# A change to a kernel

A Trainium2 kernel in Tile. Each change is traced through the code before it is run; then its result is given, and at the end why.

## The inputs

From the reference program:

~~~python
D_MODEL = 1024
BATCH = 1
SEQ = 512
DEPTH = 1
LN_EPS = 1e-5
RMS_EPS = 1e-6
GLA_HEADS = 4
GLA_DK = D_MODEL // 2
GLA_DV = D_MODEL
GLA_HK = GLA_DK // GLA_HEADS
GLA_HV = GLA_DV // GLA_HEADS
GLA_GATE_RANK = 16
GLA_TAU = 16.0
GLA_CHUNK = 64
MLA_HEADS = 8
MLA_Q_RANK = 384
MLA_KV_RANK = 256
MLA_NOPE = 128
MLA_ROPE = 64
MLA_V = 128
MLA_QK = MLA_NOPE + MLA_ROPE
ROPE_THETA = 10000.0
Q_BLOCK = 128
D_FF = 4 * D_MODEL
N_BRANCH = 2
DEEPNORM_ALPHA = (2.0 * DEPTH) ** 0.25
DEEPNORM_BETA = (8.0 * DEPTH) ** -0.25
IN_SPLITS = (GLA_DK, GLA_DK, GLA_DV, GLA_DV, GLA_GATE_RANK, MLA_Q_RANK, MLA_KV_RANK + MLA_ROPE, N_BRANCH * D_MODEL)
D_IN = sum(IN_SPLITS)
kernel_name = 'hybrid_gla_mla_deepnorm_block'
~~~

The reference program's inputs, by name, type and shape:

~~~text
x: float32 [1, 512, 1024]
positions: int32 [1, 512]
ln_in_g: float32 [1024]
ln_in_b: float32 [1024]
w_in: float32 [1, 1024, 5840]
w_gla_a2: float32 [1, 16, 512]
b_gla_a2: float32 [1, 512]
gla_norm_g: float32 [1, 1024]
w_o_gla: float32 [1, 1024, 1024]
q_a_norm_g: float32 [1, 384]
w_q_b: float32 [1, 384, 1536]
kv_a_norm_g: float32 [1, 256]
w_kv_b: float32 [1, 256, 2048]
w_o_mla: float32 [1, 1024, 1024]
b_gate: float32 [1, 2048]
w_out: float32 [1, 1024, 1024]
ln1_g: float32 [1, 1024]
ln1_b: float32 [1, 1024]
w_ff1: float32 [1, 1024, 4096]
w_ff2: float32 [1, 4096, 1024]
ln2_g: float32 [1, 1024]
ln2_b: float32 [1, 1024]
~~~

## The kernel

This version passes the check below. Parts that the changes do not touch are left out, as marked.

~~~python
import math
from contextlib import ExitStack
import numpy as np
import concourse.bass as bass
import concourse.tile as tile
from concourse import mybir
from concourse._compat import with_exitstack
F32 = mybir.dt.float32
F32R = mybir.dt.float32r
BF = mybir.dt.bfloat16
I32 = mybir.dt.int32
U8 = mybir.dt.uint8
AF = mybir.ActivationFunctionType
ALU = mybir.AluOpType
AX = mybir.AxisListType
P = 128
T = 512
D = 1024
NT = T // P
NK = D // P
LN_EPS = 1e-5
RMS_EPS = 1e-6
GH = 4
HV = 256
MH = 8
QR = 384
KVR = 256
NOPE = 128
ROPE = 64
HQ = NOPE + ROPE
DFF = 4 * D
ALPHA = 2.0 ** 0.25
C_Q, C_K, C_V, C_R, C_A, C_G = 0, 512, 1024, 2048, 3072, 3792
LAT = 720
LQ = 16
LKV = 400
LKR = 656
MAGIC = 12582912.0
# ... lines 39 to 41 left out
PI_F = float(np.nextafter(np.float32(math.pi), np.float32(0.0)))
LEVELS = (1, 2, 4, 8, 16, 32, 64)
PACK_A = P + 2 * NK
PACK_B = 3 + 2 + NK + GH + 2 * NK + 2 * NK + P + 32
@with_exitstack
def tile_hybrid_block(ctx: ExitStack, tc: tile.TileContext, I, out, dbg=None):
    nc = tc.nc
    dbg = dbg or {}
    consts = ctx.enter_context(tc.tile_pool(name="consts", bufs=1))
    pa = ctx.enter_context(tc.tile_pool(name="pa", bufs=32))
    pb = ctx.enter_context(tc.tile_pool(name="pb", bufs=22))
    sm = ctx.enter_context(tc.tile_pool(name="sm", bufs=4))
    pm = ctx.enter_context(tc.tile_pool(name="pm", bufs=4, space=bass.MemoryType.PSUM))
    px = ctx.enter_context(tc.tile_pool(name="px", bufs=4, space=bass.MemoryType.PSUM))
    pd = ctx.enter_context(tc.tile_pool(name="pd", bufs=1, space=bass.MemoryType.DRAM))
    uid = [0]
    def nm(s):
        uid[0] += 1
        return f"{s}_{uid[0]}"
    TAG_C = ('h0', 'qn', 'PT1', 'res', 'bc', 'T1', 'T2')
    TAG_W = {'wraw': 3, 'whi': 2, 'wlo': 2}
    def A(shape, dt=F32, n="a"):
        tag, bufs = ("C", 8) if n in TAG_C else (n, TAG_W[n]) if n in TAG_W else ("A", 24)
        return pa.tile(shape, dt, tag=tag, bufs=bufs, name=nm(n))
    def B(shape, dt=F32, n="b"):
        return pb.tile(shape, dt, tag="B", name=nm(n))
    def S(shape, dt=F32, n="s"):
        return sm.tile(shape, dt, tag=n, name=nm(n))
    def DR(shape, n):
        n = nm(n)
        return pd.tile(shape, F32, tag=n, name=n)
    def MM(n="mm"):
        return pm.tile([P, T], F32, tag="mm", name=nm(n))
    def PX(shape=(P, T), dt=F32, n="px"):
        return px.tile(list(shape), dt, tag="px", name=nm(n))
    def f(ap):
        return ap.bitcast(F32)
# ... lines 79 to 83 left out
    mm = nc.tensor.matmul
    def bcast_row(name):
        t = A([P, D], F32, "bc")
        src = I[name]
        nc.scalar.dma_start(t, bass.AP(tensor=src.tensor, offset=src.offset, ap=[[0, P], [1, D]]))
        return t
    def split(src, hi, lo, scale=None):
        if scale is None:
            act(hi, src, AF.Copy)
            return vtt(lo, src, f(hi), op=ALU.subtract)
        else:
            act(hi, src, AF.Copy, scale=scale)
            return stt(lo, src, scale, f(hi), op0=ALU.mult, op1=ALU.subtract)
    ca = consts.tile([P, PACK_A], F32, name="ca")
    nc.scalar.dma_start(ca, I["c_pack_a"])
    xt = []
    def load_x(*tts):
        for tt in tts:
            t = A([P, D], F32, "x")
            for c in (slice(0, T), slice(T, D)) if tt == 0 else (slice(0, D),):
                nc.sync.dma_start(t[:, c], I["x"][tt * P:(tt + 1) * P, c])
            xt.append(t)
# ... lines 106 to 109 left out
    mhalf = consts.tile([P, 8], F32, name="mhalf")
    nc.vector.memset(mhalf, -0.5)
    identr = consts.tile([P, P], F32R, name="identr")
    identb = consts.tile([P, P], BF, name="identb")
    negb = consts.tile([P, P], BF, name="negb")
    stream = []
    st = {"dma": 0, "spl": 0, "gates": ()}
    DMA_AHEAD, SPLIT_AHEAD = 2, 1
    later = {}
    def plan(name, c0, n, k_lo=0, k_hi=None, heads=None, res=False, per=2):
        w = I[name]
        K = w.shape[0] // P
        k_hi = K if k_hi is None else k_hi
        idx = []
        for k0 in range(k_lo, k_hi, per):
            nk = min(per, k_hi - k0)
            if heads is None:
                src = w.rearrange("(k p) n -> p k n", p=P)
                dmas = [(slice(0, nk), src[:, k0:k0 + nk, c0:c0 + n], None)]
            else:
                hw, h0, nh = heads
                src = w.rearrange("(k p) (h c) -> p k h c", p=P, c=hw)
                cw = n // nh
                dmas = [(kk, src[:, k0 + kk, h0:h0 + nh, c0:c0 + cw], cw) for kk in range(nk)]
            idx.append(len(stream))
            stream.append({"dmas": dmas, "nk": nk, "n": n, "res": res})
        return {"idx": idx, "nk": k_hi - k_lo, "per": per}
# ... lines 137 to 149 left out
    def pump(i):
        fetch(i + 1 + DMA_AHEAD)
        while st["spl"] < min(len(stream), i + 2 + SPLIT_AHEAD):
# ... lines 153 to 167 left out
            if "post2" in e:
                later[st["spl"] + 2] = lambda p=e["post2"], r=raw: p(r)
            later.pop(st["spl"], lambda: None)()
            st["spl"] += 1
    def weights(pl, k):
        per = pl["per"]
        i = pl["idx"][k // per]
        pump(i)
        hi, lo = stream[i]["w"]
        return hi[:, k % per, :], lo[:, k % per, :]
    active = []
    def spawn(g):
        active.append(g)
        return g
    def step(g):
        try:
            next(g)
        except StopIteration:
            active.remove(g)
    WID = [2]
    def tick(width):
        for g in list(active[:width or WID[0]]):
            step(g)
    def finish(*gs):
        while any(g in active for g in gs):
            for g in list(active):
                if g in gs:
                    step(g)
    def part(x, i, c):
        return x[i][:, c] if isinstance(x, tuple) else x[:, i, c]
    def gemm_fm(pl, xs, n, evac, width=None, toks=slice(0, T), accs=None, guard=None):
        na = n // P
        accs = accs or [MM() for _ in range(na)]
        for k in range(pl["nk"]):
            hi, lo = weights(pl, k)
            xh, xl = part(xs[k], 0, toks), part(xs[k], 1, toks)
            first, last = k == 0, k == pl["nk"] - 1
            for a in range(na):
                c = slice(a * P, (a + 1) * P)
                o = accs[a][:, toks]
                mm(o, hi[:, c], xh, start=first, stop=False)
                mm(o, hi[:, c], xl, start=False, stop=False)
                mm(o, lo[:, c], xh, start=False, stop=last)
            if not last:
                tick(width)
        if guard:
            guard()
        if evac is not None:
            for a in range(na):
                evac(a, accs[a])
                if a == na // 2 - 1:
                    pump(pl["idx"][-1] + 1)
        tick(width)
        return accs
    def gemm_tm(pls, xs, n, evac, width=None, tts=range(NT), guard=None, ks=None, accs=None, new=None, fine=False):
        accs = {} if accs is None else accs
        share = n <= 256 and len(pls) == 1 and len(tts) == NT
        nk = pls[0]["nk"]
        for k in ks or range(nk):
            ws = [weights(pl, k) for pl in pls]
            first, last = k == 0, k == nk - 1
            for tt in tts:
                c = slice(tt * P, (tt + 1) * P)
                xh, xl = xs[k][:, 0, c], xs[k][:, 1, c]
                for j, (hi, lo) in enumerate(ws):
                    if first:
                        if share and tt % 2:
                            accs[tt, j] = accs[tt - 1, j][:, 256:]
                        else:
                            accs[tt, j] = (new or MM)()
                    o = accs[tt, j][:, :n]
                    opens = first and not (share and tt % 2)
                    mm(o, xh, hi[:, :n], start=opens, stop=False, skip_group_check=share)
                    mm(o, xh, lo[:, :n], start=False, stop=False, skip_group_check=share)
                    mm(o, xl, hi[:, :n], start=False, stop=last, skip_group_check=share)
                if fine:
                    tick(width)
            if not last and not fine:
                tick(width)
        if evac is None:
            return accs
        if guard:
            guard()
        todo = [(tt, j) for tt in tts for j in range(len(pls))]
        for i, (tt, j) in enumerate(todo):
            evac(tt, j, accs[tt, j])
            if i == len(todo) // 2 - 1:
                pump(pls[-1]["idx"][-1] + 1)
        tick(width)
    HOMES = "wwrawarawawawa"
    half = LAT // 2
    PL = {}
    for i in range(2):
        PL["lat", i] = plan("w_in", C_A + i * half, half, res=True)
    PL["q"] = plan("w_in", C_Q, T)
    PL["k"] = plan("w_in", C_K, T)
    for hp in range(2):
        PL["v", hp] = plan("w_in", C_V + hp * T, T)
        PL["r", hp] = plan("w_in", C_R + hp * T, T)
    def plan_qr(g):
        PL["qr", g] = plan("w_q_b", NOPE, 4 * ROPE, heads=(HQ, 4 * g, 4))
    for mb in range(2):
        PL["g", 0, mb] = plan("w_in", C_G + mb * T, T)
    WQ = {}
    HOME = {"w": ("whi", "wlo"), "r": ("wraw", "wraw"), "a": ("xh", "xl")}
    FMO = (("11", 0), ("21", 1), ("t1", 2), ("22", 5), ("t2", 3), ("t3", 6), ("t4", 4))
    HELD = (("21", "f1"),)
    UNITS = {"g1": ("w_in", C_G + D), "f1": ("w_ff1", 3 * D)}
    def plan_src(key, seq, homes):
        PL[key] = []
        for n, op in enumerate(seq):
            PL[key].append(len(stream))
            stream.append({"src": lambda q=(key, op): WQ[q], "nk": 2, "n": T, "res": False, "ahead": 2,
                           "home": homes[n % len(homes)]})
    def u_src(key, i, j, g):
        name, c0 = UNITS[key]
        src = I[name].rearrange("(k p) n -> p k n", p=P)
        c0 += j * T + g * 256
        return src[:, i:8:2, c0:c0 + 256]
    def u_sum(key, a, to, g, x, new=None):
        src = WQ[key, (a, g)]
        t = WQ[key, (to, g)] = src if new is None else new
        with tc.issue_after(st["lo"].ins):
            vtt(t, src, x, op=ALU.add)
    def plan_unit(key, ops=[op for op, _ in FMO]):
        for op in ops:
            for g in range(2):
                PL[key, op, g] = len(stream)
                e = {"nk": 4, "n": 256, "res": False}
                if op[0] != "t" and (op, key) not in HELD:
                    e["dmas"] = [(slice(0, 4), u_src(key, int(op[0]) - 1, int(op[1]) - 1, g), None)]
                else:
                    e["src"] = lambda q=(key, (op, g)): WQ[q]
                if op == "22":
                    e["post"] = lambda raw, q=(key, "t1", "t2", g): u_sum(*q, raw)
                    if key == "f1":
                        e["post2"] = lambda raw, q=(key, "12", "t3", g): u_sum(*q, raw)
                elif op == "t2":
                    e["post2" if key == "f1" else "post"] = lambda raw, q=(key, "t2", "t4", g): u_sum(*q, WQ[q[0], ("21", q[3])])
                stream.append(e)
    plan_unit("g1")
    plan_qr(0)
    PL["yg", 0] = plan("w_o_gla", 0, T)
    def plan_pair(pr):
        PL["qn", pr] = plan("w_q_b", 0, 2 * P, heads=(HQ, 2 * pr, 2))
        PL["kn", pr] = plan("w_kv_b", 0, 2 * P, heads=(2 * P, 2 * pr, 2))
        PL["mv", pr] = plan("w_kv_b", P, 2 * P, heads=(2 * P, 2 * pr, 2))
    plan_pair(0)
    plan_qr(1)
    PL["yg", 1] = plan("w_o_gla", T, T)
    plan_pair(1)
    plan_pair(2)
    plan_pair(3)
    for mb in range(2):
        PL["ym", mb] = plan("w_o_mla", mb * T, T)
    def plan_zip(key, specs):
        pls = [{"idx": [], "nk": 8, "per": 2} for _ in specs]
        for k0 in range(0, 8, 2):
            for j, (name, c0, kb, res) in enumerate(specs):
                pls[j]["idx"] += plan(name, c0, T, kb + k0, kb + k0 + 2, res=res)["idx"]
        PL[key] = pls
    plan_zip("out", [("w_out", 0, 0, True), ("w_out", T, 0, True)])
    FC = 4
    F1 = [((0, 4), (4, 2), (6, 2))] + [tuple((b, 2) for b in range(0, 8, 2))] * 2 + [()]
    WIN = (("11", 0, 0), ("21", 0, 1), ("11", 1, 0), ("21", 1, 1), ("T1", 0, 2), ("T1", 1, 2), ("T2", 0, 3), ("T2", 1, 3),
           ("T4", 0, 4), ("T4", 1, 4), ("22", 0, 5), ("22", 1, 5), ("T3", 0, 6), ("T3", 1, 6))
    fb = 0
    for ci in range(FC):
        nb = 8
        for b, w in F1[ci]:
            PL["f1", ci, b] = plan("w_ff1", (fb + b) * P, w * P, res=(ci == 0 and b == 0), per=8 // w)
        if ci < FC - 1:
            plan_src(("f2", ci), [(op, hf) for op, hf, _ in WIN], HOMES)
        else:
            plan_unit("f1")
            plan_zip("f2last", [("w_ff2", 0, fb, True), ("w_ff2", T, fb, True)])
        fb += nb
    def ln_rows(src, dst, mv, on_act=False):
        bst = S([P, 2, 6], F32, "bst")
        for j in range(2):
            nc.vector.bn_stats(bst[:, j, :], src[:, j * T:(j + 1) * T])
        nc.vector.bn_aggr(mv, bst)
        vts(mv[:, 1:2], mv[:, 1:2], LN_EPS, None, op0=ALU.add)
        gtt(mv[:, 1:2], mv[:, 1:2], mhalf[:, 0:1], op=ALU.pow)
        if on_act:
            nmr = S([P, 1], F32, "nmr")
            end = stt(nmr, mv[:, 0:1], -1.0, mv[:, 1:2], op0=ALU.mult, op1=ALU.mult)
            for j in range(2):
                c = slice(j * T, (j + 1) * T)
                act(dst[:, c], src[:, c], AF.Identity, scale=mv[:, 1:2], bias=nmr)
            return end
        else:
            vts(dst, src, mv[:, 0:1], mv[:, 1:2], op0=ALU.subtract, op1=ALU.mult)
    def ln_transpose(rows, g, b, outs, hf, alt=False, n="h0"):
        tk = slice(hf * 256, (hf + 1) * 256)
        for k in range(NK):
            if len(outs) <= k:
                outs.append(A([P, 2, T], F32R, n) if n == "h0" else (B([P, T], F32R, n), B([P, T], F32R, n)))
            p = MM() if alt and k in (4, 5) else PX()
            for i in range(2):
                nc.tensor.transpose(p[:, i * P:(i + 1) * P], rows[2 * hf + i][:, k * P:(k + 1) * P], ident)
            tmp = B([P, 256], F32, "lnt")
            hi, lo = part(outs[k], 0, tk), part(outs[k], 1, tk)
            ha = act(hi, p[:, :256], AF.Identity, scale=g[:, k:k + 1], bias=b[:, k:k + 1])
            if alt and k % 2:
                act(tmp, p[:, :256], AF.Identity, scale=g[:, k:k + 1], bias=b[:, k:k + 1])
            else:
                vts(tmp, p[:, :256], g[:, k:k + 1], b[:, k:k + 1], op0=ALU.mult, op1=ALU.add)
            hd = vtt(lo, tmp, f(hi), op=ALU.subtract)
            if n == "h1":
                st["ln"] = (ha, hd)
            yield hd
    mvin = consts.tile([P, NT, 2], F32, name="mvin")
    hT = []
    def ln_in0():
        end = ln_rows(xt[0], xt[0], mvin[:, 0, :], on_act=True)
        with tc.issue_after(end.ins):
            ln_rows(xt[1], xt[1], mvin[:, 1, :])
        yield from ln_transpose(xt, g_in, b_in, hT, 0, alt=True)
# ... lines 387 to 390 left out
    cb = consts.tile([P, PACK_B], F32, name="cb")
# ... lines 392 to 394 left out
    posi = consts.tile([P, NT], I32, name="posi")
    nc.scalar.dma_start(posi, I["positions"].rearrange("(t p) -> p t", p=P))
    lmask = consts.tile([P, len(LEVELS), 64], U8, name="lmask")
# ... lines 398 to 403 left out
    hbg = consts.tile([P, 2 * NK], F32, name="hbg")
    cs2 = consts.tile([P, NT, ROPE], F32, name="cs2")
    sn2 = consts.tile([P, NT, ROPE], F32, name="sn2")
    def prep():
# ... lines 408 to 411 left out
        posf = consts.tile([P, NT], F32, name="posf")
# ... lines 413 to 437 left out
    def rope(src, cs, sn, dst, tmp, tmp2):
        vtt(tmp, src, cs, op=ALU.mult)
        vtt(tmp2[..., 0:32], src[..., 32:64], sn[..., 0:32], op=ALU.mult)
        vtt(tmp2[..., 32:64], src[..., 0:32], sn[..., 32:64], op=ALU.mult)
        gtt(dst, tmp, tmp2, op=ALU.add)
    lat = [None] * NT
    def ev_lat(i):
        def e(a, j, ps):
            if lat[a] is None:
                lat[a] = A([P, LAT], F32, "lat")
            if (a + i) % 2 == 0:
                nc.vector.tensor_copy(lat[a][:, i * half:(i + 1) * half], ps[:, :half])
            else:
                act(lat[a][:, i * half:(i + 1) * half], ps[:, :half], AF.Copy)
        return e
    QK = [None] * GH
    def ev_q(a, ps):
        QK[a] = A([P, 2, T], F32, "qk")
        act(QK[a][:, 1, :], ps, AF.Copy, scale=P ** -0.5)
    def ev_k(a, ps):
        nc.vector.tensor_copy(QK[a][:, 0, :], ps)
    qlT, ckT, qld, ckd, GL, KKs = [], [], [], [], [], []
    aT = B([80, T], F32R, "aT")
    wa = B([80, T], F32R, "wa")
    def rms_T(c0, n, g, outs, rest):
# ... lines 463 to 474 left out
        for k in range(n // P):
# ... lines 476 to 479 left out
            o = A([P, 2, T], F32R, "latT")
            split(p, o[:, 0, :], o[:, 1, :], scale=g[:, k:k + 1])
            outs.append(o)
            rest.append(DR([P, 2, T], "latd"))
# ... lines 484 to 495 left out
        at = B([16, T], F32, "at")
# ... lines 497 to 522 left out
    def latents2():
        yield from rms_T(LQ, QR, qag, qlT, qld)
        qlT.clear()
        yield from rms_T(LKV, KVR, kvg, ckT, ckd)
        ckT.clear()
        kr = B([P, NT, ROPE], F32, "kr")
        kt1 = B([P, NT, ROPE], F32, "kt1")
# ... lines 530 to 540 left out
        KK = A([P, 2, T], F32R, "KK")
# ... lines 542 to 550 left out
        KKs.append(KK)
    def lr(t2, s):
        v = t2[:, 0, :]
        return bass.AP(tensor=v.tensor, offset=v.offset, ap=[v.ap[0], [2 * s, T // (2 * s)], [T + s, 2], [1, s]])
    def pairs(v, s):
        return v.rearrange("p (n two s) -> p n two s", two=2, s=s)
    Vh = [None] * GH
    Rg = [None] * GH
    ogT = [None] * NK
    def proj_v(hp, guard=None):
        hs = (2 * hp, 2 * hp + 1)
        def e(a, j, ps):
            for i, h in enumerate(hs):
                if Vh[h] is None:
                    Vh[h] = (A([P, NT, HV], F32R, "vh"), A([P, NT, HV], F32R, "vl"))
                split(ps[:, i * HV:(i + 1) * HV], Vh[h][0][:, a, :], Vh[h][1][:, a, :])
        gemm_tm([PL["v", hp]], hT, T, e, guard=guard)
    def proj_r(hp):
        hs = (2 * hp, 2 * hp + 1)
        def e(a, j, ps):
            th = B([P, T], F32, "th")
            act(th, ps, AF.Tanh, scale=0.5)
            for i, h in enumerate(hs):
                if Rg[h] is None:
                    Rg[h] = A([P, NT, HV], F32, "rg")
                stt(Rg[h][:, a, :], th[:, i * HV:(i + 1) * HV], 1.0, ps[:, i * HV:(i + 1) * HV],
                    op0=ALU.add, op1=ALU.mult)
        gemm_tm([PL["r", hp]], hT, T, e)
    SS = [None] * GH
    def rows(s):
        return P - s if s >= 32 else P
    def gla_levels(h):
# ... lines 583 to 587 left out
        SD = B([P, NT, P], F32, "SD")
        SDf = SD.rearrange("p t i -> p (t i)")
        s128 = s256 = None
        def advance(s):
            Rv, Pv = pairs(rp[:, 0, :], s), pairs(rp[:, 1, :], s)
            n = T // (2 * s)
            gtt(Rv[:, :, 0, :], Rv[:, :, 0, :], Pv[:, :, 1, s - 1:s].to_broadcast([P, n, s]), op=ALU.add)
            gtt(Pv[:, :, 1, :], Pv[:, :, 1, :], Pv[:, :, 0, s - 1:s].to_broadcast([P, n, s]), op=ALU.add)
        def vec(s):
            E = B([P, T], F32, "E")
            act(pairs(E, s), lr(rp, s), AF.Exp, scale=1.0 / 16.0)
            M = B([P, T], F32, "M")
            vtt(pairs(M, s), pairs(E, s), lr(qk, s), op=ALU.mult)
            if s < 256:
                advance(s)
            return M
        def take(s, p):
# ... lines 605 to 612 left out
            elif s == 128:
                s128 = B([P, 2, 2, P], F32R, "s128")
                split(p[:, :256].rearrange("p (a b) -> p a b", b=P), s128[:, 0], s128[:, 1])
            else:
                s256 = A([P, 2, 2, 2 * P], F32R, "s256")
                split(p.rearrange("p (a b) -> p a b", b=256), s256[:, 0], s256[:, 1])
        q1 = B([P, NT, 64], F32, "q1")
        act(q1, pairs(rp[:, 1, :], 1)[:, :, 1, :], AF.Exp, scale=1.0 / 16.0)
        xs = [B([P, 2, 192], F32, "x1") for _ in range(2)]
        for i in range(2):
            t2 = slice(2 * i * P, 2 * (i + 1) * P)
            act(xs[i][:, :, :P], qk[:, 1, t2].rearrange("p (t i) -> p t i", i=P), AF.Copy)
            vtt(xs[i][:, :, P:], q1[:, 2 * i:2 * i + 2, :],
                qk[:, 1, t2].rearrange("p (t n two) -> p t n two", t=2, two=2)[:, :, :, 1], op=ALU.mult)
        advance(1)
        yield
        px1 = []
        for i in range(2):
            p = PX()
            for t in range(2):
                c = slice((2 * i + t) * P, (2 * i + t + 1) * P)
                mm(p[:, t * 192:(t + 1) * 192], qk[:, 0, c], xs[i][:, t, :], start=True, stop=True)
            px1.append(p)
        s = 2
        M = vec(2)
# ... lines 638 to 645 left out
        while s < T:
            p = PX()
            if s <= 64:
                for tt in range(NT):
                    c = slice(tt * P, (tt + 1) * P)
                    mm(p[:rows(s), tt * 64:(tt + 1) * 64].rearrange("p (n s) -> p n s", s=s),
                       M[:, tt * P:tt * P + rows(s)], pairs(M[:, c], s)[:, :, 1, :], start=True, stop=True)
# ... lines 653 to 663 left out
            if s < T:
                M = vec(s)
# ... lines 666 to 672 left out
    def gla_out(h):
        while SS[h] is None or Vh[h] is None or Rg[h] is None:
            yield
        sd, s128, s256 = SS[h]
        def blk(j, i, w):
            if i == j:
                return sd[:, w, i, :]
            if j // 2 == i // 2:
                return s128[:, w, j // 2, :]
            return s256[:, w, j, (i - 2) * P:(i - 1) * P]
        vh, vl = Vh[h]
        ss = S([P, NT], F32, "gss")
        ps = []
        for i in range(NT):
            if i % 2 == 0:
                ps.append(PX())
            o = ps[i // 2][:, (i % 2) * HV:(i % 2 + 1) * HV]
            for j in range(i + 1):
                mm(o, blk(j, i, 0), vh[:, j, :], start=j == 0, stop=False)
                mm(o, blk(j, i, 0), vl[:, j, :], start=False, stop=False)
                mm(o, blk(j, i, 1), vh[:, j, :], start=False, stop=j == i)
            sq = B([P, HV], F32, "osq")
            act(sq, o, AF.Square, accum_out=ss[:, i:i + 1])
            if i >= 1:
                yield
        vts(ss, ss, 4.0 / HV, 4.0 * RMS_EPS, op0=ALU.mult, op1=ALU.add)
        rs = S([P, NT], F32, "grs")
        gtt(rs, ss, mhalf[:, :NT], op=ALU.pow)
        yield
        og = [B([P, 2, HV], F32, "og") for _ in range(2)]
        for i in range(NT):
            o = ps[i // 2][:, (i % 2) * HV:(i % 2 + 1) * HV]
            stt(og[i // 2][:, i % 2, :], o, rs[:, i:i + 1], Rg[h][:, i, :], op0=ALU.mult, op1=ALU.mult)
        yield
        for kk in range(2):
            k = 2 * h + kk
            p = PX()
            for tt in range(NT):
                nc.tensor.transpose(p[:, tt * P:(tt + 1) * P], og[tt // 2][:, tt % 2, kk * P:(kk + 1) * P], ident)
            yield
            o = A([P, 2, T], F32R, "ogT")
            split(p, o[:, 0, :], o[:, 1, :], scale=glg[:, k:k + 1])
            ogT[k] = o
    omT = [None] * MH
    STAG = 3
    QS = [None] * MH
    scale = HQ ** -0.5
    def mla_qr(g):
        qst = []
        def ev_qr(a, j, ps):
            src = ps[:, :4 * ROPE].rearrange("p (h c) -> p h c", c=ROPE)
            csb = cs2[:, a, None, :].to_broadcast([P, 4, ROPE])
            snb = sn2[:, a, None, :].to_broadcast([P, 4, ROPE])
            if a == 0:
                pump(PL["qr", g]["idx"][-1] + 1)
            t1 = B([P, 4, ROPE], F32, "rt1")
            t2 = B([P, 4, ROPE], F32, "rt2")
            with tc.issue_after(st["lo"].ins):
                rope(src, csb, snb, t1, t1, t2)
            q2 = B([P, 4, 2, ROPE], F32R, "q2")
            split(t1, q2[:, :, 0, :], q2[:, :, 1, :], scale=scale)
            qst.append(q2)
        gemm_tm([PL["qr", g]], qlT, 4 * ROPE, ev_qr)
        def tr():
            for h in range(4):
                p = PX(dt=F32R)
                for tt in range(NT):
                    nc.tensor.transpose(p[:, tt * P:(tt + 1) * P], qst[tt][:, h].rearrange("p a b -> p (a b)"), identr)
                yield
                q = B([P, T], F32R, "QS")
                act(q, f(p), AF.Copy)
                QS[4 * g + h] = q
        return spawn(tr())
    def mla_pair(pr):
        vt = [None] * NT
        qn = [None] * 2
        kn = [None] * 2
        def ev_v(a, j, ps):
            t = B([P, 2, 256], F32R, "mv")
            split(ps[:, :256], t[:, 0, :], t[:, 1, :])
            vt[a] = t
        def ev_n(dst, sc):
            def e(a, ps):
                dst[a] = A([P, 2, T], F32R, "qn")
                split(ps, dst[a][:, 0, :], dst[a][:, 1, :], scale=sc)
            return e
        gemm_fm(PL["qn", pr], qlT, 256, ev_n(qn, scale))
        gemm_fm(PL["kn", pr], ckT, 256, ev_n(kn, None))
        return ([spawn(mla_head(2 * pr + a, a, qn[a], kn[a], vt)) for a in range(2)],
                lambda guard=None: gemm_tm([PL["mv", pr]], ckT, 256, ev_v, guard=guard))
    def mla_head(h, hl, qn, kn, vt):
        for _ in range((0 if h == MH - 1 else STAG) * hl):
            yield
        KK, qs = KKs[0], QS[h]
        Ps = []
        P02 = B([P, T], F32, "P02")
        for i in range(NT):
            n = P * (i + 1)
            nn = max(n, 2 * P)
            c = slice(i * P, (i + 1) * P)
            p = PX()
            o = p[:, :nn]
            mm(o, qn[:, 0, c], kn[:, 0, :nn], start=True, stop=False)
            mm(o, qn[:, 0, c], kn[:, 1, :nn], start=False, stop=False)
            mm(o, qn[:, 1, c], kn[:, 0, :nn], start=False, stop=False)
            mm(o, qs[:, c], KK[:, 0, :nn], start=False, stop=False)
            mm(o, qs[:, c], KK[:, 1, :nn], start=False, stop=False)
            mm(p[:, c], identb, negb, start=False, stop=True)
            mx = S([P, 1], F32, "mx")
            nc.vector.tensor_reduce(mx, p[:, :n], axis=AX.X, op=ALU.max, negate=True)
            Pm = P02[:, :P] if i == 0 else P02[:, P:] if i == 2 else B([P, T], F32, "Pm")
            sme = S([P, 1], F32, "sme")
            act(Pm[:, :n], p[:, :n], AF.Exp, bias=mx, accum_out=sme)
            nc.vector.reciprocal(sme, sme)
            vts(Pm[:, :n], Pm[:, :n], sme, None, op0=ALU.mult)
            Ps.append(Pm)
            if i != 0:
                yield
        PT = [A([P, 2, T], F32R, "PT0"), A([P, 2, T], F32R, "PT1"), B([P, 2, 256], F32R, "PT2")]
        plan_t = ([(i, 0, i) for i in range(4)], [(i - 1, 1, i) for i in range(1, 4)] + [(3, 3, 3)],
                  [(i - 2, 2, i) for i in range(2, 4)])
        for b, (pl, pt) in enumerate(zip(plan_t, PT)):
            n = len(pl) * P
            p = PX()
            for cc, j, i in pl:
                nc.tensor.transpose(p[:, cc * P:(cc + 1) * P], Ps[i][:, j * P:(j + 1) * P], ident)
            split(p[:, :n], pt[:, 0, :], pt[:, 1, :])
            if b != 1:
                yield
        PT0, PT1, PT2 = PT
        while vt[NT - 1] is None:
            yield
        o = PX()
        for j in range(NT):
            c = slice(hl * P, (hl + 1) * P)
            vh, vl = vt[j][:, 0, c], vt[j][:, 1, c]
            if j == 0:
                ph, pl, od = PT0[:, 0, :], PT0[:, 1, :], o
            elif j == 1:
                ph, pl, od = PT1[:, 0, :384], PT1[:, 1, :384], o[:, 128:]
            elif j == 2:
                ph, pl, od = PT2[:, 0, :], PT2[:, 1, :], o[:, 256:]
            else:
                ph, pl, od = PT1[:, 0, 384:], PT1[:, 1, 384:], o[:, 384:]
            mm(od, vh, ph, start=j == 0, stop=False)
            mm(od, vh, pl, start=False, stop=False)
            mm(od, vl, ph, start=False, stop=j == NT - 1)
        yield
        om = A([P, 2, T], F32R, "omT")
        st["om"] = split(o, om[:, 0, :], om[:, 1, :])
        omT[h] = om
    def ln_in1():
        for i in range(4):
            if i == 0:
                load_x(2)
            if i == 2:
                load_x(3)
            yield
        with tc.issue_after(last_in.ins):
            for tt in (2, 3):
                ln_rows(xt[tt], xt[tt], mvin[:, tt, :])
        yield
        yield from ln_transpose(xt, g_in, b_in, hT, 1, alt=False)
    t_ln1 = spawn(ln_in1())
    t_prep = None
    for hf in range(2):
        if hf == 1:
            finish(t_ln1)
            t_prep = spawn(prep())
        for i in range(2):
            gemm_tm([PL["lat", i]], hT, half, ev_lat(i), tts=(2 * hf, 2 * hf + 1))
    t_lat = spawn(latents())
    gemm_fm(PL["q"], hT, T, ev_q)
    t_lat2 = spawn(latents2())
    gemm_fm(PL["k"], hT, T, ev_k)
    finish(t_prep, t_lat)
    lv = [False] * GH
    def lane_levels():
        for h in range(GH):
            yield from gla_levels(h)
            lv[h] = True
    def lane_out():
        for h in range(GH):
            yield from gla_out(h)
    t_lv, t_out = spawn(lane_levels()), spawn(lane_out())
    def levels_upto(h):
        while not lv[h]:
            step(t_lv)
    WID[0] = 3
    proj_v(0)
    proj_r(0)
    finish(t_lat2)
    proj_v(1, lambda: levels_upto(1))
    proj_r(1)
    t_gla = [t_lv, t_out]
    def op_sums(srcs, new, ops):
        for p in range(4):
            raw = A([P, 2, T], F32, "hraw")
            for i in range(2):
                h = srcs[2 * p + i]
                vtt(raw[:, i], f(part(h, 0, slice(0, T))), f(part(h, 1, slice(0, T))), op=ALU.add)
            yield
            a11, a12, a21, a22 = raw[:, 0, :256], raw[:, 1, :256], raw[:, 0, 256:], raw[:, 1, 256:]
            X = A([P, 4, 256], F32, "hx")
            vtt(X[:, 0], a21, a22, op=ALU.subtract)
            vtt(X[:, 1], X[:, 0], a11, op=ALU.subtract)
# ... lines 879 to 881 left out
            o = {0: (0, 0), 1: (1, 0), 4: (1, 1)}
            o = {ph: tuple(part(srcs[2 * p + i], w, slice(256 * h, 256 * h + 256)) for w in range(2))
                 for ph, (i, h) in o.items()}
            xs = new()
            for i in range(2):
                xh, xl = xs[i]
                split(X[:, 2 * i:2 * i + 2], xh, xl)
                o[(2, 5)[i]], o[(3, 6)[i]] = (xh[:, 0], xl[:, 0]), (xh[:, 1], xl[:, 1])
            yield
            ops.append(o)
    def u_load(key, op, dma=nc.sync.dma_start):
        for g in range(2):
            t = WQ[key, (op, g)] = A([P, 4, 256], F32, "wq")
            dma(t, u_src(key, *{"21": (1, 0)}.get(op, (0, 1)), g))
            if op[0] == "t":
                nc.gpsimd.dma_start(t, u_src(key, *{"t1": (0, 0), "t3": (1, 1)}[op], g), accum_op=ALU.add)
    def unit(key, ops, evac, after=None, pb=None):
        bank, e1, e5, u2 = {}, {}, {}, {}
        def prod(op):
            ph = dict(FMO)[op]
            opens = ph in (0, 2, 1)
            for g in range(2):
# ... lines 904 to 909 left out
                for k in range(4):
# ... lines 911 to 913 left out
                    for a in range(2):
                        c = slice(a * P, (a + 1) * P)
                        oa = o[:, a * 256:(a + 1) * 256]
                        mm(oa, hi[:, k, c], xh, start=opens and k == 0 and a == 0, stop=False, skip_group_check=True)
# ... lines 918 to 934 left out
                    evac(1, 0, g, u2[g], True)
                elif ph == 6:
                    vtt(e5[g], e5[g], o, op=ALU.subtract)
                    evac(1, 1, g, e5[g], True)
                elif ph == 4:
                    evac(0, 1, g, o, False)
            if after:
                after(op)
        return prod
    def gemm_unit(key, ops, evac, after=None):
        prod = unit(key, ops, evac, after)
        for op, _ in FMO:
            prod(op)
    gt = [None] * NK
    def gate(br, m, ps, tk):
        if gt[m] is None:
            gt[m] = A([P, 2, T], F32, "gt")
        act(gt[m][:, br, tk], ps, AF.Tanh, scale=0.5, bias=hbg[:, br * NK + m:br * NK + m + 1])
    def ev_gate(j, i, g, ps, _):
        for a in range(2):
            gate(1, 4 * j + 2 * g + a, ps[:, a * 256:(a + 1) * 256], slice(256 * i, 256 * i + 256))
    hops = []
    def h_sums():
        yield from op_sums(hT,
                           lambda: [[B([P, 2, 256], F32R, "sh") for _ in range(2)] for _ in range(2)], hops)
    t_h = spawn(h_sums())
    u_load("g1", "t1")
    for mb in range(2):
        gemm_fm(PL["g", 0, mb], hT, T, lambda a, ps: gate(0, 4 * mb + a, ps, slice(0, T)))
    finish(*t_gla)
    def after(op):
        if op == "11":
            u_load("g1", "t3")
            u_load("g1", "21")
        if op in ("t2", "t4"):
            for outs, rest in {"t2": ((qlT, qld),), "t4": ((ckT, ckd),)}[op]:
                for d in rest:
                    outs.append(A([P, 2, T], F32R, "latT"))
                    nc.sync.dma_start(f(outs[-1]), d)
    gemm_unit("g1", hops, ev_gate, after)
    hT = hops = None
    def y_gla(mb):
        def ev_y(a, ps):
            g = gt[mb * 4 + a]
            stt(g[:, 0, :], g[:, 0, :], 1.0, ps, op0=ALU.add, op1=ALU.mult)
        gemm_fm(PL["yg", mb], ogT, T, ev_y)
    mT = []
    def y_mla(mb, guard=None):
        def ev_y2(a, ps):
            g = gt[mb * 4 + a]
            stt(g[:, 1, :], g[:, 1, :], 1.0, ps, op0=ALU.add, op1=ALU.mult)
            vtt(g[:, 0, :], g[:, 0, :], g[:, 1, :], op=ALU.add)
            m = A([P, 2, T], F32R, "mT")
            st["om"] = split(g[:, 0, :], m[:, 0, :], m[:, 1, :], scale=0.5)
            mT.append(m)
        gemm_fm(PL["ym", mb], omT_lazy, T, ev_y2, guard=guard)
    class Lazy:
        def __getitem__(self, h):
            while omT[h] is None:
                tick(2)
            return omT[h]
    omT_lazy = Lazy()
    mla_qr(0)
    WID[0] = 2
    y_gla(0)
    WID[0] = 4
    t0, mv = mla_pair(0)
    mv()
    mla_qr(1)
    y_gla(1)
    t1, mv = mla_pair(1)
    mv(lambda: finish(*t0))
    t2, mv = mla_pair(2)
    mv(lambda: finish(*t1))
    t3, mv = mla_pair(3)
    mv(lambda: finish(*t2))
    y_mla(0)
    res = []
    def residual():
        for tt in range(NT):
            t = A([P, D], F32, "res")
            nc.sync.dma_start(t, I["x"][tt * P:(tt + 1) * P, :])
            res.append(t)
            yield
        bg, bb = bcast_row("ln_in_g"), bcast_row("ln_in_b")
        yield
        act(bg, bg, AF.Copy, scale=ALPHA)
        act(bb, bb, AF.Copy, scale=ALPHA)
        yield
        while len(mT) < NK:
            yield
        for tt in range(NT):
            t = res[tt]
            with tc.issue_after(st["om"].ins):
                stt(t, t, mvin[:, tt, 0:1], bg, op0=ALU.subtract, op1=ALU.mult)
                stt(t, t, mvin[:, tt, 1:2], bb, op0=ALU.mult, op1=ALU.add)
            yield
    def ev_res(a, j, ps):
        vtt(res[a][:, j * T:(j + 1) * T], ps, res[a][:, j * T:(j + 1) * T], op=ALU.add)
    acc01 = {}
    t_res = spawn(residual())
    def out_early():
        gemm_tm(PL["out"], mT, T, None, tts=(0, 1), ks=range(4), accs=acc01, new=PX)
    y_mla(1, out_early)
    h1T = []
    def ln1(hf):
        for tt in (2 * hf, 2 * hf + 1):
            mv = S([P, 2], F32, "mv")
            ln_rows(res[tt], res[tt], mv)
        yield
        for k, _ in enumerate(ln_transpose(res, ln1g, ln1b, h1T, hf, n="h1")):
            if k % 2:
                yield
    gemm_tm(PL["out"], mT, T, ev_res, tts=(0, 1), ks=range(4, NK), accs=acc01)
    finish(t_res)
    t_ln = spawn(ln1(0))
    gemm_tm(PL["out"], mT, T, ev_res, tts=(2, 3), fine=True)
    finish(t_ln)
    st["gates"] = st["ln"]
    t_ln = spawn(ln1(1))
    accs = gemm_fm(PL["f1", 0, 0], h1T, T, None, toks=slice(0, 256))
    finish(t_ln)
    def residual1():
        bg, bb = bcast_row("ln1_g"), bcast_row("ln1_b")
        yield
        with tc.issue_after(st["ln"][1].ins):
            vts(bg, bg, ALPHA, None, op0=ALU.mult)
            vts(bb, bb, ALPHA, None, op0=ALU.mult)
            vtt(res[0], res[0], bg, op=ALU.mult)
        yield
        for tt in range(NT):
            if tt:
                vtt(res[tt], res[tt], bg, op=ALU.mult)
            vtt(res[tt], res[tt], bb, op=ALU.add)
            yield
    def ln2(tt, bst=None, end=None):
        mv = S([P, 2], F32, "mv")
        r = res[tt]
        if bst is None:
            bst = S([P, 2, 6], F32, "bst")
            for j in range(2):
                nc.vector.bn_stats(bst[:, j, :], r[:, j * T:(j + 1) * T])
        nc.vector.bn_aggr(mv, bst)
        vts(mv[:, 1:2], mv[:, 1:2], LN_EPS, None, op0=ALU.add)
        gtt(mv[:, 1:2], mv[:, 1:2], mhalf[:, 0:1], op=ALU.pow)
        w = T if end is None else D - 256
        for src, c in ((r[:, :w], slice(0, w)), (r[:, w:] if end is None else end, slice(w, D))):
            stt(r[:, c], src, mv[:, 0:1], bg[:, c], op0=ALU.subtract, op1=ALU.mult)
        for j in range(2):
            c = slice(j * T, (j + 1) * T)
            stt(r[:, c], r[:, c], mv[:, 1:2], bb[:, c], op0=ALU.mult, op1=ALU.add)
            nc.sync.dma_start(out[tt * P:(tt + 1) * P, c], r[:, c])
        yield
    def win_load(ci):
        w2 = I["w_ff2"].rearrange("(k p) n -> p k n", p=P)
        for op, i, j in (("12", 0, 1), ("11", 0, 0), ("22", 1, 1), ("21", 1, 0)):
            for hf in range(2):
                t = A([P, 2, T], F32, "wq")
                k0 = 8 * ci + 4 * hf + i
                nc.gpsimd.dma_start(t, w2[:, k0:k0 + 3:2, j * T:(j + 1) * T])
                WQ[("f2", ci), (op, hf)] = t
    def win_sums(ci):
        def held(*a, **kw):
            with ExitStack() as gates:
                if "ev" in st:
                    gates.enter_context(tc.issue_after(st["ev"].ins))
                vtt(*a, **kw)
        for hf in range(2):
            q12 = WQ.pop((("f2", ci), ("12", hf)))
            t1 = WQ[("f2", ci), ("T1", hf)] = A([P, 2, T], F32, "T1")
            held(t1, q12, WQ[("f2", ci), ("11", hf)], op=ALU.subtract)
            yield
            held(q12, WQ[("f2", ci), ("22", hf)], q12, op=ALU.subtract)
            WQ[("f2", ci), ("T3", hf)] = q12
            yield
            t2 = WQ[("f2", ci), ("T2", hf)] = A([P, 2, T], F32, "T2")
            held(t2, q12, WQ[("f2", ci), ("11", hf)], op=ALU.add)
            yield
    def win_hid(R, ops):
        a11, a12, a21, a22 = R[:, 0, :256], R[:, 1, :256], R[:, 0, 256:], R[:, 1, 256:]
        X = A([P, 4, 256], F32, "hx")
# ... lines 1116 to 1121 left out
        xh, xl = A([P, 4, 256], F32R, "xh"), A([P, 4, 256], F32R, "xl")
        split(X, xh, xl)
        yield
        t = B([P, 2, 256], F32R, "a22")
        split(a22, t[:, 0], t[:, 1])
        ops[2], ops[3], ops[5], ops[6] = [(xh[:, i], xl[:, i]) for i in range(4)]
        ops[4] = (t[:, 0], t[:, 1])
        yield
    def win_f2(ci, hid):
        bank = {}
        for n, (op, hf, ph) in enumerate(WIN):
# ... lines 1133 to 1135 left out
            for pp in range(2):
                for t in range(2):
                    key = ({3: 0, 6: 0, 5: 2}.get(ph, ph), t)
                    opens = key not in bank
                    if opens:
                        bank[key] = (PX if key[0] < 2 else MM)()
                    o, c = bank[key], slice(t * P, (t + 1) * P)
                    while ph not in hid[2 * hf + pp]:
                        tick(4)
# ... lines 1145 to 1149 left out
            if n in (5, 6):
                t2, q21 = WT.pop((ci, n - 5))
                vtt(t2, t2, q21, op=ALU.subtract)
                WQ[("f2", ci), ("T4", n - 5)] = t2
            if hf == 1:
                for t in range(2):
# ... lines 1156 to 1167 left out
            if ci == FC - 2 and n == U0:
                t_h1.append(spawn(h1_sums()))
            if ci == FC - 2 and n == U2:
                fetch(PL["f1", "22", 0] + 1)
            if ci == FC - 2 and n == U1:
                u_load("f1", "t1")
            if ci == FC - 2 and n == U3:
                u_load("f1", "21")
    class Halves:
        def __init__(self, ts, j, g, a):
            self.ts, self.j, self.g, self.a = ts, j, g, a
        def __getitem__(self, ix):
            _, w, c = ix
            i, t0 = divmod(c.start, 256)
            while (self.j, i, self.g) not in self.ts:
                tick(4)
            return self.ts[self.j, i, self.g][:, w, self.a, t0:t0 + P]
    hops, t_h1 = [], []
    def h1_new():
        t = [A([P, 2, 2, 256], F32R, "sh1") for _ in range(2)]
        return [(x[:, 0], x[:, 1]) for x in t]
    def h1_sums():
        yield from op_sums(h1T, h1_new, hops)
    WT = {}
    U0, U1, U2, U3 = 10, 9, 9, 11
    for ci in range(FC):
# ... lines 1194 to 1198 left out
        def ev_h(a, ps):
# ... lines 1200 to 1204 left out
            R = ops["R"]
            act(R[:, a % 2, :], r, AF.Square)
            if a % 2:
                h1 = A([P, 2, 2, 256], F32R, "h1p")
                split(R[:, :, :256], h1[:, 0], h1[:, 1])
                ops[0], ops[1] = [(h1[:, 0, i], h1[:, 1, i]) for i in range(2)]
                spawn(win_hid(R, ops))
        for b, w in F1[ci]:
            if ci == 0 and b == 0:
                gemm_fm(PL["f1", ci, b], h1T, T, ev_h, toks=slice(256, T), accs=accs)
                t_r1 = spawn(residual1())
            else:
                gemm_fm(PL["f1", ci, b], h1T, w * P, ev_h, width=2)
            if win and b == 0:
                t_ws = spawn(win_sums(ci))
        if ci == 0:
            finish(t_r1)
        if win:
            finish(t_ws)
            for hf in range(2):
                WT[ci, hf] = (WQ[("f2", ci), ("T2", hf)], WQ[("f2", ci), ("21", hf)])
            win_f2(ci, hid)
        else:
            hts = {}
            def ev_u(j, i, g, ps, sb):
                def later():
                    for _ in range(1 + 4 * i):
                        yield
                    r = ps if sb else B([P, T], F32, "relu")
                    act(r, ps, AF.Relu)
                    hh = A([P, 2, 2, 256], F32R, "hid0")
                    act(r, r, AF.Square)
                    act(hh[:, 0], r.rearrange("p (a c) -> p a c", a=2), AF.Copy)
                    yield
                    vtt(hh[:, 1], r.rearrange("p (a c) -> p a c", a=2), f(hh[:, 0]), op=ALU.subtract)
                    hts[j, i, g] = hh
                spawn(later())
            rows = []
            def after1(op):
                if op == "11":
                    u_load("f1", "12")
                if op == "t2":
                    rows.extend(bcast_row(n) for n in ("ln2_g", "ln2_b"))
            gemm_unit("f1", hops, ev_u, after1)
            bg, bb = rows
            hid = [Halves(hts, j, g, a) for j in range(2) for g in range(2) for a in range(2)]
            gemm_tm(PL["f2last"], hid, T, ev_res, tts=(0, 1))
            spawn(ln2(0))
            spawn(ln2(1))
            gemm_tm(PL["f2last"], hid, T, ev_res, tts=(2,))
            spawn(ln2(2))
            tt, r, bst = 3, res[3], S([P, 4, 6], F32, "bst4")
            end = PX()[:, :256]
            with tc.issue_after(st["ins"].ins):
                act(end, r[:, D - 256:], AF.Copy)
            for c0, n in ((0, T), (T, 256), (T + 256, 256)):
                last = c0 > T
                acc = end if last else MM()[:, :n]
                ws = slice(c0 % T, c0 % T + n)
                for k in range(nb):
                    hi, lo = weights(PL["f2last"][c0 // T], k)
# ... lines 1266 to 1273 left out
                for j in range(n // 256):
                    nc.vector.bn_stats(bst[:, c0 // 256 + j, :], acc[:, j * 256:(j + 1) * 256])
            finish(spawn(ln2(3, bst, end)))
_FLAT = {
    'x': (T, D), 'positions': (T,), 'ln_in_g': (D,), 'ln_in_b': (D,), 'w_in': (D, 5840), 'w_gla_a2': (16, 512),
    'w_o_gla': (D, D), 'w_q_b': (QR, MH * HQ), 'w_kv_b': (KVR, MH * 256), 'w_o_mla': (D, D), 'w_out': (D, D),
    'ln1_g': (D,), 'ln1_b': (D,), 'w_ff1': (D, DFF), 'w_ff2': (DFF, D), 'ln2_g': (D,), 'ln2_b': (D,),
}
def _host(inputs):
    arrays = {n: np.ascontiguousarray(np.asarray(inputs[n]).reshape(s)) for n, s in _FLAT.items()}
    def cols(name):
        return np.asarray(inputs[name]).reshape(-1, P).T
# ... lines 1286 to 1300 left out
def kernel(**inputs):
# ... lines 1302 to 1306 left out
    for name, a in _host(inputs).items():
        arrays[f"in_{name}_dram"] = a
        aps[name] = nc.dram_tensor(f"in_{name}_dram", a.shape, mybir.dt.from_np(a.dtype), kind="ExternalInput").ap()
    o = nc.dram_tensor("out_0_dram", (T, D), F32, kind="ExternalOutput").ap()
# ... lines 1311 to 1315 left out
~~~

## The check

Each version is built for the chip and then run in the instruction-level simulator with its race detector on. The run must end, and the outputs must be finite and agree with the reference within bounds. A version can fail by a data race, a semaphore race, a deadlock, NaN or inf, wrong values, a read of memory that it has not written, or a refusal by the build. The simulator fills memory that was never written with NaN and refuses most reads of bytes that still belong to an earlier tile. Tile gives a tile its slot at its first write; tiles of one tag take their slots in the order in which the code first writes them, while other ready work may be reordered; a deadlock over slots is found when the kernel is built.

## Change 1, to the kernel above

~~~diff
--- before.py
+++ after.py
@@ -311,7 +311,8 @@
     def plan_pair(pr):
         PL["qn", pr] = plan("w_q_b", 0, 2 * P, heads=(HQ, 2 * pr, 2))
         PL["kn", pr] = plan("w_kv_b", 0, 2 * P, heads=(2 * P, 2 * pr, 2))
-        PL["mv", pr] = plan("w_kv_b", P, 2 * P, heads=(2 * P, 2 * pr, 2))
+        if pr % 2 == 0:
+            PL["mv", pr // 2] = plan("w_kv_b", P, 4 * P, heads=(2 * P, 2 * pr, 4))
     plan_pair(0)
     plan_qr(1)
     PL["yg", 1] = plan("w_o_gla", T, T)
@@ -743,13 +744,16 @@
                 act(q, f(p), AF.Copy)
                 QS[4 * g + h] = q
         return spawn(tr())
+    VT = {}
     def mla_pair(pr):
-        vt = [None] * NT
+        if pr % 2 == 0:
+            VT[pr // 2] = [None] * NT
+        vt = VT[pr // 2]
         qn = [None] * 2
         kn = [None] * 2
         def ev_v(a, j, ps):
-            t = B([P, 2, 256], F32R, "mv")
-            split(ps[:, :256], t[:, 0, :], t[:, 1, :])
+            t = A([P, 2, T], F32R, "mv")
+            split(ps, t[:, 0, :], t[:, 1, :])
             vt[a] = t
         def ev_n(dst, sc):
             def e(a, ps):
@@ -758,9 +762,9 @@
             return e
         gemm_fm(PL["qn", pr], qlT, 256, ev_n(qn, scale))
         gemm_fm(PL["kn", pr], ckT, 256, ev_n(kn, None))
-        return ([spawn(mla_head(2 * pr + a, a, qn[a], kn[a], vt)) for a in range(2)],
-                lambda guard=None: gemm_tm([PL["mv", pr]], ckT, 256, ev_v, guard=guard))
-    def mla_head(h, hl, qn, kn, vt):
+        return ([spawn(mla_head(2 * pr + a, a, qn[a], kn[a], vt, pr % 2)) for a in range(2)],
+                lambda guard=None: gemm_tm([PL["mv", pr // 2]], ckT, T, ev_v, guard=guard))
+    def mla_head(h, hl, qn, kn, vt, odd):
         for _ in range((0 if h == MH - 1 else STAG) * hl):
             yield
         KK, qs = KKs[0], QS[h]
@@ -804,7 +808,7 @@
             yield
         o = PX()
         for j in range(NT):
-            c = slice(hl * P, (hl + 1) * P)
+            c = slice((2 * odd + hl) * P, (2 * odd + hl + 1) * P)
             vh, vl = vt[j][:, 0, c], vt[j][:, 1, c]
             if j == 0:
                 ph, pl, od = PT0[:, 0, :], PT0[:, 1, :], o
@@ -1002,12 +1006,12 @@
     mv()
     mla_qr(1)
     y_gla(1)
-    t1, mv = mla_pair(1)
-    mv(lambda: finish(*t0))
+    t1, _ = mla_pair(1)
+    finish(*t0)
     t2, mv = mla_pair(2)
     mv(lambda: finish(*t1))
-    t3, mv = mla_pair(3)
-    mv(lambda: finish(*t2))
+    t3, _ = mla_pair(3)
+    finish(*t2)
     y_mla(0)
     res = []
     def residual():
~~~

### Trace

1. Hunks in the diff's order.
- `plan_pair`: stream entries "mv" drop from four of n=256 to two of n=512, keyed `pr // 2`, with `heads=(2 * P, 2 * pr, 4)`.
- `mla_pair` head: the `vt` list moves to `VT[pr // 2]`, shared by two pairs.
- `ev_v`: the tile moves from pool `pb`, tag B, [P,2,256], to `A([P, 2, T], F32R, "mv")`. The whole bank `ps` is split.
- return: heads get `pr % 2`; the lambda runs `gemm_tm` with n=T on `PL["mv", pr // 2]`.
- `mla_head`: parameter `odd`; the column slice becomes `(2 * odd + hl) * P`.
- call site: pairs 1 and 3 run `finish(*t0)` and `finish(*t2)` in place of a value gemm with that guard.

2. Is the wider weight source right? In `plan`, cw = n // nh = 512 // 4 = 128 and `src[:, k0 + kk, h0:h0 + nh, c0:c0 + cw]` takes columns 128:256 of heads 0..3 (pr=0) or 4..7 (pr=2). `w_kv_b` has 256 rows, so K=2 and there is one entry with nk=2, n=512. `PL["q"]` is an entry of the same nk and n, so the weight tile is no larger than one already used. Closed.

3. Does stream order match use? Planned: qn0, kn0, mv0, qr1, yg1, qn1, kn1, qn2, kn2, mv1, qn3, kn3, ym. Used: `mla_pair(0)`, `mv()`, `mla_qr(1)`, `y_gla(1)`, pair 1, pair 2, `mv(...)` (the lambda with pr=2, key 1), pair 3, `y_mla`. The same order. Closed by `PL["mv", pr // 2]`.

4. Is the head index right? Head 2*pr+a reads columns (2*(pr%2)+a)*128. Head 3 (pr=1, a=1) reads 384:512, which is the fourth head of the first group. Head 6 (pr=3, a=0) reads 256:384 of the second group, heads 4..7. Values agree. `vt[NT - 1] is None` still keeps a head from reading before `ev_v` has been traced.

5. PSUM. `share = n <= 256 and ...` is now false, so `accs[tt, j] = (new or MM)()` runs four times where two banks were used before. Pool `pm` has 4 buffers, so the gemm by itself fits. Each group starts with `opens` true in its own bank, so no clear touches another group; the Trainium skill's page on PSUM says such a clear covers the whole 2 KiB bank, and [P,512] F32 is exactly one. Each output is 512 columns, which is legal.

6. Does tag A have room for four more tiles when `mv()` is traced? The tag has 24 slots (`("A", 24)`). Names outside `TAG_C` and `TAG_W` land there. Tiles written earlier and read later than the first `mv()`:
- `gt`: 8 tiles (NK=8), read by `y_gla(1)` and `y_mla`.
- `ogT`: 8 tiles, all written by `gla_out` (`finish(*t_gla)` precedes), and all read once more by `gemm_fm(PL["yg", 1], ogT, ...)`, which comes after `mv()`.
- `latT`: `qlT` 3 (384/128) and `ckT` 2 (256/128), reloaded in `after`, read by pairs 1 to 3.
- `KK`: 1, read by every head.
The sum is 8+8+5+1 = 22. Two slots remain. `qn` and `PT1` are in tag C; `x`, `lat`, `vh`, `vl`, `rg` and `qk` have no printed reader left by then.

7. The new evacuation writes vt[0], vt[1], vt[2], vt[3] in that order, each `act(hi, ...)` being the first write of an A tile. vt[0] and vt[1] take slots 23 and 24. vt[2] needs one of the 22 to be released, and vt[0], vt[1] are themselves held until heads 2 and 3 have read them. `PT0` and `omT` also use tag A, but tiles traced after vt[3] cannot supply slots. A head's `PT0` traced before would only take another.

8. Which of the 22 can be released first? `gt` needs `y_mla`; `qlT` needs qn3; `ckT` needs kn3; `KK` needs the last head. Only `ogT` is near, through `y_gla(1)`. Question: can `y_gla(1)` run while vt[2] and vt[3] wait, since ready work may be reordered?

9. The accumulators of token tiles 2 and 3 stay in their `pm` banks until vt[2] and vt[3] have slots. That leaves 2 of 4 banks. `mla_qr(1)` has n=256, so `share` is true and it takes 2 banks, evacuates into tag B and gives them back. `y_gla(1)` then has na=4 and asks for 4 banks; accs[0] and accs[1] get them, accs[2] waits.

10. Could accs[0] and accs[1] run through all k on their own, be evacuated in place by `stt(g[:, 0, :], ...)`, and hand over their banks? `plan("w_o_gla", T, T)` has K=8, per=2: four stream entries, none resident. `TAG_W` gives `whi` and `wlo` 2 slots each. Entries 0 and 1 (k=0..3) fill both. Entry 0 is read by `mm(o, hi[:, c], xh, ...)` for a=0..3, so it is not released until accs[2] and accs[3] have run at k=0 and 1. Entry 2 needs that slot, so accs[0] stops after k=3 and never reaches `stop=last`.

The lines that pick the tag inside `pump` are left out; the names "whi"/"wlo" in `TAG_W` and `HOME` are what the printed lines show.

11. The cycle: vt[2] waits for an `ogT` slot; `ogT` waits for accs[2] and accs[3] of `y_gla(1)`; these wait for the banks of the value gemm's tiles 2 and 3; those banks wait for the splits into vt[2] and vt[3]. Heads 0 and 1 cannot break it: `mm(od, vh, ph, ...)` at j=2 reads vt[2]. Before the change the value tiles went to tag B, and the two spare A slots were left for `PT0` and `omT`.

12. Remaining place: `finish(*t0)` without a gemm. Heads 0 and 1 need vt[3], traced by the first `mv()`, so the Python loop ends. At the second group `ogT` is gone from the count, which leaves 8+5+1 plus `omT` and both value groups (up to 8) within reach, so the first group is the tight one. No unordered access appears: every new read goes through a tracked tile.

13. Weighing: indices, weights and PSUM groups are consistent, so wrong values are not expected. The slot count, 22 live plus 4 in 24, with the release behind banks held by the same four tiles, makes a slot deadlock certain as far as the printed lines go. It would be found when the kernel is built. The doubt left is whether some A tile counted as live is released earlier in unseen lines. The forecast is a deadlock.

Verdict before the run: it deadlocks (chance of passing: 7 in 100).

### Result

The version deadlocked.

~~~text
DeadlockException: Deadlock detected!
Tile mv_662_3500 (needed by I-3501, InstActivation from kernel.py::92) is waiting for a slot of tag 'A' of pool 'pa' (bufs=24); all of that tag's slots are held by KK_203_1085, gt_463_2365, gt_464_2367, gt_468_2375, gt_469_2377, gt_516_2617, gt_517_2619, gt_521_2627, gt_522_2629, latT_566_2979, latT_567_2981, latT_568_2983, latT_579_3112, latT_580_3114, mv_657_3488, mv_658_3491, ogT_318_1670, ogT_328_1710, ogT_376_1957, ogT_381_1989, ogT_460_2342, ogT_473_2391, ogT_526_2642, ogT_528_2650.
Tile whi_726_3764 (needed by I-3766, InstActivation from kernel.py::162) is waiting for a slot of tag 'whi' of pool 'pa' (bufs=2); all of that tag's slots are held by whi_686_3599, whi_689_3617.
Tile wraw_740_3867 (needed by I-3868, InstDMACopy from kernel.py::148) is waiting for a slot of tag 'wraw' of pool 'pa' (bufs=3); all of that tag's slots are held by wraw_688_3615, wraw_725_3762, wraw_735_3831.
Tile mm_710_3684 (needed by I-3692, InstMatmult from kernel.py::208) is waiting for a slot of tag 'mm' of pool 'pm' (bufs=4); all of that tag's slots are held by mm_647_3440, mm_648_3444, mm_708_3682, mm_709_3683.
If the tiles on a line above must be live at the same time, raise bufs= for their tag or give some of them another tag.
  line 1315, in kernel: with _tile.TileContext(nc, schedule_with_timeline_sim=True) as tc:
~~~

## Trying a fix

Steps 7 to 11 found this fault: `mv_662_3500` waits for tag 'A' (24 slots: 8 gt, 8 ogT, 5 latT, 1 KK, 2 mv), while `mm_710_3684` waits behind mm_647_3440 and mm_648_3444. The first value gemm has to run after `y_gla(1)` releases ogT, with its stream entry moved likewise.

~~~diff
--- before.py
+++ after.py
@@ -312,9 +312,10 @@
         PL["qn", pr] = plan("w_q_b", 0, 2 * P, heads=(HQ, 2 * pr, 2))
         PL["kn", pr] = plan("w_kv_b", 0, 2 * P, heads=(2 * P, 2 * pr, 2))
-        if pr % 2 == 0:
-            PL["mv", pr // 2] = plan("w_kv_b", P, 4 * P, heads=(2 * P, 2 * pr, 4))
+        if pr == 2:
+            PL["mv", 1] = plan("w_kv_b", P, 4 * P, heads=(2 * P, 2 * pr, 4))
     plan_pair(0)
     plan_qr(1)
     PL["yg", 1] = plan("w_o_gla", T, T)
+    PL["mv", 0] = plan("w_kv_b", P, 4 * P, heads=(2 * P, 0, 4))
     plan_pair(1)
     plan_pair(2)
@@ -1004,7 +1005,7 @@
     WID[0] = 4
     t0, mv = mla_pair(0)
-    mv()
     mla_qr(1)
     y_gla(1)
+    mv()
     t1, _ = mla_pair(1)
     finish(*t0)
~~~

After `y_gla(1)` tag A holds 8 gt, 5 latT, KK and two PT0, 16 tiles; four mv make 20. At the second value gemm 18 plus four make 22, and head 4's PT0 makes 23 of 24. Heads 0 and 1 now wait with PT1 in tag C, where four qn/kn and two PT1 make 6 of 8. Stream order matches use. The remaining risk is in the hidden lines of `pump`, and it is small beside the counted room. Chance of passing: 85 in 100.

The patched version passed the check.

The run confirms that the build orders the patched version and that its values agree; the slot totals of the forecast are not reported by a pass, and the patched version was not run on a chip. The patch cures the fault and keeps the merged value gemms and their tag-A tiles. In the traced order, the part of heads 0 and 1 behind `while vt[NT - 1] is None` now comes after `y_gla(1)`. That the gemm "has to run" after `y_gla(1)` is too strong: the message also names more buffers or another tag. The moved stream entry and the moved call were not tested apart.

## Why change 1 failed

The deciding rule is that a tile waits at its first write until a slot of its tag is released, so the release must not depend on work behind that wait. The rule comes from the check's text and is borne out by the message.

Before the change the value tiles were in tag B, so their evacuation did not wait on `ogT`, and `share` put two token tiles in one bank.

On a chip. The build stops while the instructions are being ordered, so no program exists and nothing reaches a chip.

The trace in hindsight. Steps 6 to 11 decided it, and they hold. The holder list bears out the sums of steps 6 and 7, and the lines for 'mm' and 'whi' bear out steps 9 and 10.

Step 10 rested on the left-out tag choice in `pump`; the message's tag 'whi' with bufs=2 settles that. Step 13's doubt, whether an A tile is released earlier in unseen lines, is settled by the holder list. Step 12's sum does not show that the second group has room: with four `omT` tiles its own count is 8+5+1+4+8 = 26, more than 24. What makes room is that `finish(*t1)` is traced before that group's first write and its matmuls are the last reads of the first group. The second group was not reached in the failing version; the patched version, which keeps that group in tag A, passed. The runs showed no second fault.

To carry over. When a change adds tiles to a tag, count that tag's live tiles at each new first write. If the count exceeds the slots, ask whether the work that releases a slot needs anything, such as a PSUM bank or a slot of another tag, that is held until the waiting write has run.
